# A change to a kernel

A Trainium2 kernel in Tile. Each change is traced through the code before it is run; then its result is given, and at the end why.

## The inputs

From the reference program:

~~~python
D_MODEL = 1024
BATCH = 1
SEQ = 2048
DEPTH = 1
CHUNK = 64
N_MIXERS = 4
N_HEADS = 16
HEAD_DIM = D_MODEL // N_HEADS
SB_BLOCK = 128
GMLP_BLOCK = 128
GMLP_WIDTH = 2 * D_MODEL
GMLP_GROUPS = 8
CONV_WIDTH = 3
BAND_CHUNKS = 8
REL_CLIP = 128
D_FF = -(-8 * D_MODEL // (3 * 256)) * 256
EPS = 1e-6
kernel_name = "hybrid_chunk_causal_trunk"
_drawn_inputs = setup_inputs
def setup_inputs(seed: int = 0) -> dict:
    key = jax.random.key(seed)
    ks = jax.random.split(key, 21)
    na, nb, ncv, nd = (_n_layers_of(m) for m in range(N_MIXERS))
    D = D_MODEL
    nrm = lambda k, shape: jax.random.normal(k, shape, jnp.float32)
    return {
        "x": nrm(ks[0], (BATCH, SEQ, D)),
        "c": nrm(ks[1], (BATCH, D)),
        "ada_w": _dense(ks[2], (DEPTH, D, 6 * D), D, 0.5),
        "ada_b": 0.02 * nrm(ks[3], (DEPTH, 6 * D)),
        "norm_g": 1.0 + 0.1 * nrm(ks[4], (DEPTH, 4, D)),
        "ffn_w_in": _dense(ks[5], (DEPTH, D, 2 * D_FF), D),
        "ffn_w_out": _dense(ks[6], (DEPTH, D_FF, D), D_FF),
        "sb_w_qkv": _dense(ks[7], (na, D, 3 * D), D),
        "sb_w_o": _dense(ks[8], (na, D, D), D),
        "sg_w_in": _dense(ks[9], (nb, D, 2 * GMLP_WIDTH), D),
        "sg_ln_g": 1.0 + 0.1 * nrm(ks[10], (nb, GMLP_WIDTH)),
        "sg_w_s": _dense(ks[11], (nb, GMLP_GROUPS, GMLP_BLOCK, GMLP_BLOCK), GMLP_BLOCK),
        "sg_bias": 1.0 + 0.1 * nrm(ks[12], (nb, GMLP_GROUPS, GMLP_BLOCK)),
        "sg_w_out": _dense(ks[13], (nb, GMLP_WIDTH, D), GMLP_WIDTH),
        "sc_w_in": _dense(ks[14], (ncv, D, 3 * D), D),
        "sc_conv_w": _dense(ks[15], (ncv, CONV_WIDTH, D), CONV_WIDTH),
        "sc_w_out": _dense(ks[16], (ncv, D, D), D),
        "cb_w_qkv": _dense(ks[17], (nd, D, 3 * D), D),
        "cb_rel_bias": 0.5 * nrm(ks[18], (nd, N_HEADS, 2 * REL_CLIP + 1)),
        "cb_w_o": _dense(ks[19], (nd, D, D), D),
    }
def setup_inputs(seed=0):
    import zlib
    import numpy as np
    out = dict(_drawn_inputs(seed))
    spreads = {}
    factors = {}
    for name, (base, spread) in spreads.items():
        noise = np.random.default_rng([zlib.crc32(name.encode()), seed]).standard_normal(out[name].shape)
        drawn = base * np.exp(spread * noise) if base else spread * noise
        out[name] = __import__('jax').numpy.asarray(drawn.astype(out[name].dtype))
    for name, factor in factors.items():
        out[name] = (out[name] * factor).astype(out[name].dtype)
    return out
~~~

## The kernel

This version passes the check below. Parts that the changes do not touch are left out, as marked.

~~~python
# ... lines 1 to 4 stand in the diff
from concourse.masks import make_identity
from concourse._compat import with_exitstack
F32 = mybir.dt.float32
F32R = mybir.dt.float32r
AF = mybir.ActivationFunctionType
ALU = mybir.AluOpType
PSUM = bass.MemoryType.PSUM
DRAM = bass.MemoryType.DRAM
P = 128
D = 1024
S = 2048
KC = D // P
NH = 16
HD = 64
NPAIR = NH // 2
BT = 512
NB = S // BT
FF = 2816
FC = FF // P
# ... lines 24 to 27 left out
RATE = (NPAIR * NB - AHEAD) / (NPAIR * (48 + 32 * DIAG_WEIGHT) - 24 - 8 * DIAG_WEIGHT)
VGAP = 2
BUFS = {
    "ht": 5, "whl": 4, "qt": 3, "kt": 7, "v": 7, "aT": 4, "qkn": 2, "wraw": 2,
    "tmp": 4, "w": 3, "a": 10,
}
ORDER_IN_SLOT = [
# ... lines 35 to 41 left out
def f32(ap):
    return ap.bitcast(F32)
@with_exitstack
def hybrid_trunk_kernel(
# ... lines 46 to 55 left out
    win: bass.AP,
    wout: bass.AP,
    out: bass.AP,
):
    nc = tc.nc
    const = ctx.enter_context(tc.tile_pool(name="const", bufs=1))
    dram = ctx.enter_context(tc.tile_pool(name="dram", bufs=1, space=DRAM))
# ... lines 63 to 67 left out
    nc.vector.memset(ones, 1.0)
    mhalf = const.tile([P, 1], F32, name="mhalf")
    nc.vector.memset(mhalf, -0.5)
    g_eff = const.tile([P, 2, KC], F32, name="g_eff")
    shift = const.tile([P, 2, KC], F32, name="shift")
    c_act = const.tile([P, KC], F32, name="c_act")
    b_cols = const.tile([P, 4, KC], F32, name="b_cols")
    gc = const.tile([P, 2, KC], F32, name="gc")
    gate_rows = dram.tile([2, P, D], F32, name="gate_rows")
# ... lines 77 to 83 stand in the diff
        ms = pool.tile([P, 1], F32, name=f"{tag}_ms", tag="rms_ms", bufs=4)
        nc.vector.tensor_scalar(ms, ssq, 1.0 / D, EPS, op0=ALU.mult, op1=ALU.add)
# ... lines 86 to 95 stand in the diff
    ops = ctx.enter_context(tc.tile_pool(name="ops", bufs=2, space=PSUM))
    pps = ctx.enter_context(tc.tile_pool(name="pps", bufs=2, space=PSUM))
    ctx.enter_context(
        tc.manual_schedule(
            engines={nc.tensor.engine, nc.scalar.engine, nc.vector.engine, nc.gpsimd.engine}
        )
    )
    weights, keys, values, queries = {}, {}, {}, {}
    raws = {}
    def load_weights(p, t):
        raw = att.tile([P, KC, P], F32, name=f"wr{p}_{t}", tag="wraw", bufs=BUFS["wraw"])
        nc.sync.dma_start(raw, wqkv[p, t])
        raws[p, t] = raw
    def split_weights(p, t):
        raw = raws.pop((p, t))
        hl = att.tile([P, 2, KC, P], F32R, name=f"w{p}_{t}", tag="whl", bufs=BUFS["whl"])
        nc.scalar.copy(hl[:, 0], raw)
        nc.gpsimd.tensor_tensor(hl[:, 1], raw, f32(hl[:, 0]), op=ALU.subtract)
        weights[p, t] = hl
    def ada_load(seg, half, k0, n, tag, bufs):
        w = att.tile([P, n, BT], F32, name=f"aw{seg}_{half}_{k0}", tag=tag, bufs=bufs)
        nc.sync.dma_start(w, ada_w[seg, half, :, k0 : k0 + n])
        return w
    def ada_add(acc, w, k0, i, first):
        k = k0 + i
        scale = c_act[:, k : k + 1]
        if first:
            nc.vector.tensor_scalar(acc, w[:, i], scale, None, op0=ALU.mult)
        else:
            nc.vector.scalar_tensor_tensor(acc, w[:, i], scale, acc, op0=ALU.mult, op1=ALU.add)
    def ada_cols(sums, ps, half):
        for j in range(4):
            k = half * 4 + j
            for n, acc in enumerate(sums):
                nc.tensor.matmul(
                    ps[:, k : k + 1], acc[:, j * P : (j + 1) * P], ones[:, 0:1],
                    start=n == 0, stop=n == len(sums) - 1,
                )
    def ada_done(seg, ps, which, ks=slice(0, KC)):
        if seg % 3 == 0:
            nc.vector.tensor_tensor(
                shift[:, which, ks], ps, b_cols[:, 2 * which, ks], op=ALU.add
            )
            return
        sc = att.tile([P, KC], F32, name=f"sc{which}_{ks.start}", tag="sc", bufs=1)[:, ks]
        nc.vector.tensor_tensor(sc, ps, b_cols[:, 2 * which + 1, ks], op=ALU.add)
# ... lines 142 to 148 stand in the diff
            if len(loaded) < len(chunks):
                loaded.append(ada_load(*chunks[len(loaded)], n, tag, BUFS[tag]))
        for _ in range(ahead):
            load()
        for at, (seg, half, k0) in enumerate(chunks):
            if ahead == 0 or at == 0:
                if ahead == 0:
                    load()
# ... lines 157 to 163 stand in the diff
            if ahead:
                load()
            if k0 + n < KC:
                continue
            for _ in range(3):
                yield
# ... lines 170 to 176 stand in the diff
                    yield
                nc.vector.tensor_tensor(rows[:, 0], ps, rows[:, 0], op=ALU.add)
                nc.vector.tensor_tensor(rows[:, 0], rows[:, 0], rows[:, 1], op=ALU.mult)
                nc.sync.dma_start(gate_rows[g, :, half * BT : (half + 1) * BT], rows[:, 0])
            else:
                ada_cols([acc], ps, half)
                yield
                sl = slice(4 * half, 4 * half + 4)
                ada_done(seg, ps[:, sl], 1, sl)
            yield
    x_tiles, x_norm, x_rstd = {}, {}, {}
    def x_load(b):
        for i in range(4):
            r0 = b * BT + i * P
            xt = att.tile([P, D], F32, name=f"x{b}_{i}", tag="v", bufs=BUFS["v"])
            nc.sync.dma_start(xt, x[r0 : r0 + P])
            x_tiles[b, i] = xt
    def x_square(b, i):
        xn = att.tile([P, D], F32, name=f"xn{b}_{i}", tag="kt", bufs=BUFS["kt"])
        x_norm[b, i] = xn
        x_rstd[b, i] = rms_scale(att, x_tiles[b, i], f"n0_{b}_{i}", junk=xn)
    def x_scale(b, i):
        nc.vector.tensor_scalar(
            x_norm[b, i], x_tiles.pop((b, i)), x_rstd.pop((b, i)), None, op0=ALU.mult
        )
    def x_turn(b, k):
        pt = tps.tile([P, BT], F32, name=f"xT{b}_{k}", tag="t")
        for i in range(4):
            nc.tensor.transpose(
                pt[:, i * P : (i + 1) * P], x_norm[b, i][:, k * P : (k + 1) * P], ident
            )
        return pt
    def modulate(hl, pt, which, k, name, how="aap"):
        full = att.tile([P, BT], F32, name=name, tag="tmp", bufs=BUFS["tmp"])
        gain, add = g_eff[:, which, k : k + 1], shift[:, which, k : k + 1]
        if how[0] == "a":
            nc.scalar.activation(full, pt, AF.Identity, bias=add, scale=gain)
        else:
            nc.vector.tensor_scalar(full, pt, gain, add, op0=ALU.mult, op1=ALU.add)
        if how[1] == "a":
            nc.scalar.copy(hl[:, 0], full)
        else:
            nc.vector.tensor_copy(hl[:, 0], full)
        eng = nc.gpsimd if how[2] == "p" else nc.vector
        eng.tensor_tensor(hl[:, 1], full, f32(hl[:, 0]), op=ALU.subtract)
    def h_load(p, b):
        h = []
        for k2 in range(KC // 2):
            ht = att.tile([P, 2, 2, BT], F32R, name=f"ht{p}_{b}_{k2}", tag="ht", bufs=BUFS["ht"])
            nc.sync.dma_start(f32(ht), h_s[b][:, 2 * k2 : 2 * k2 + 2])
            h += [ht[:, 0], ht[:, 1]]
        return h
    def project(p, b):
        h = h_load(p, b) if p > 0 else []
        begun = (p, b) == (0, 0)
        def first_norm(k):
            if k >= KC or begun:
                return
            if k % 2 == 0:
                ht = att.tile([P, 2, 2, BT], F32R, name=f"ht{p}_{b}_{k // 2}", tag="ht", bufs=BUFS["ht"])
                h.extend([ht[:, 0], ht[:, 1]])
                tiles.append(ht)
            modulate(h[k], x_turn(b, k), 0, k, f"hf{b}_{k}", HOW[b])
            if k % 2 == 1:
                nc.sync.dma_start(h_s[b][:, k - 1 : k + 1], f32(tiles[-1]))
        tiles = []
# ... lines 243 to 245 left out
        def product(t):
            w = weights[p, t]
            if begun:
                acc = first_acc[t]
            else:
                acc = pps.tile([P, BT], F32, name=f"pj{p}_{b}_{t}", tag="pj")
            ahead = b == NB - 1 and p + 1 < NPAIR
            for k in range(KC):
                if p == 0 and t == 1:
                    first_norm(k + 2)
                    if k == 0 and 0 < b < NB - 1:
                        x_load(b + 1)
                if p == 0 and t == 0 and 0 < b < NB - 1 and k >= 4:
                    x_square(b + 1, k - 4)
                if p == 0 and t == 2 and 0 < b < NB - 1 and k < 4:
                    x_scale(b + 1, k)
                if ahead and k == 0:
                    load_weights(p + 1, t)
                if ahead and k == 6:
                    split_weights(p + 1, t)
                if not begun:
                    mm3(acc, (w[:, 0, k], w[:, 1, k]), (h[k][:, 0], h[k][:, 1]), k == 0, k == KC - 1)
                yield
            return acc
        def split(acc, tag):
            hl = att.tile([P, 2, BT], F32R, name=f"{tag}n{p}_{b}", tag="qkn", bufs=BUFS["qkn"])
            nc.scalar.copy(hl[:, 0], acc)
            nc.vector.tensor_tensor(hl[:, 1], acc, f32(hl[:, 0]), op=ALU.subtract)
            return hl
        n = split((yield from product(1)), "k")
        kt = att.tile([P, 2, BT], F32R, name=f"kt{p}_{b}", tag="kt", bufs=BUFS["kt"])
        for e in range(2):
            for part in range(2):
# ... lines 279 to 283 left out
        qt = att.tile([P, 2, 2, BT], F32R, name=f"qt{p}_{b}", tag="qt", bufs=BUFS["qt"])
# ... lines 285 to 290 left out
        acc = yield from product(2)
        vT = att.tile([P, BT], F32, name=f"vT{p}_{b}", tag="tmp", bufs=BUFS["tmp"])
        nc.scalar.copy(vT, acc)
        for _ in range(VGAP):
            yield
        pt = pps.tile([P, 4, 2, HD], F32, name=f"vt{p}_{b}", tag="pj")
# ... lines 297 to 311 left out
    slices = 3 * KC + VGAP
# ... lines 313 to 331 left out
        for part in range(2):
# ... lines 333 to 351 left out
    def break_sticks(i, r):
        p, e, qb, sc = units[i]
        left, rest, a, n = sticks.pop((i, r))
# ... lines 355 to 372 left out
    def turn(i, j):
        p, e, qb, sc = units[i]
        rb0 = j if sc == qb else 0
        pt = tps.tile([P, BT], F32, name=f"t{i}_{j}", tag="t")
# ... lines 377 to 381 left out
    def split_high(i, j):
        p, e, qb, sc = units[i]
        t0 = j * P if sc == qb else 0
        pt = turned[i, j]
        if i >= whole_from:
            full = att.tile([P, BT], F32, name=f"aT{i}_{j}", tag="aT", bufs=BUFS["aT"])
# ... lines 388 to 391 left out
        hl = att.tile([P, 2, BT], F32R, name=f"aT{i}_{j}", tag="aT", bufs=BUFS["aT"])
        nc.scalar.copy(hl[:, 0, t0:], pt[:, t0:])
        halves[i, j] = hl, t0
    def split_low(i, j):
        if i >= whole_from:
            return
        hl, t0 = halves[i, j]
        pt = turned.pop((i, j))
        nc.vector.tensor_tensor(
            hl[:, 1, t0:], pt[:, t0:], f32(hl[:, 0, t0:]), op=ALU.subtract
        )
    def weigh_values(i, j):
        p, e, qb, sc = units[i]
        hl, t0 = halves.pop((i, j))
        if sc == qb and j == 0:
            accs[p, e, qb] = ops.tile([P, BT], F32, name=f"o{p}_{e}_{qb}", tag="o")
        acc = accs[p, e, qb]
        lhs = values[p, sc][:, j, e].rearrange("p a d -> p (a d)")
        if i >= whole_from:
            parts = [(f32(lhs), hl[:, t0:])]
        else:
            parts = [(lhs, hl[:, part, t0:]) for part in range(2)]
        for part, (vals, moving) in enumerate(parts):
            nc.tensor.matmul(
                acc[:, t0:], vals, moving,
                start=sc == qb and j == 0 and part == 0,
                stop=sc == 0 and j == 3 and part == len(parts) - 1,
            )
        if sc == 0 and j == 3:
            o = att.tile([P, BT], F32, name=f"os{p}_{e}_{qb}", tag="tmp", bufs=BUFS["tmp"])
            nc.scalar.copy(o, acc)
            for part in range(2):
                nc.sync.dma_start(
                    o_s[qb][part, p, e * HD : (e + 1) * HD], o[part * HD : (part + 1) * HD]
# ... lines 426 to 429 left out
    nc.scalar.activation(c_act, c_act, AF.Silu)
# ... lines 431 to 440 left out
    for k in range(KC):
        pt = x_turn(0, k)
        xT = att.tile([P, BT], F32, name=f"xTs{k}", tag="a", bufs=BUFS["a"])
        nc.scalar.copy(xT, pt)
        turned_x.append(xT)
    first_acc = {
        1: pps.tile([P, BT], F32, name="pj0_0_1", tag="pj"),
        0: pps.tile([P, BT], F32, name="pj0_0_0", tag="pj"),
        2: ops.tile([P, BT], F32, name="pj0_0_2", tag="o"),
    }
    first_h, stores = [], []
    for half in range(2):
        ks = slice(4 * half, 4 * half + 4)
        sums = {}
        for seg in (0, 1):
            sums[seg] = [
                att.tile([P, BT], F32, name=f"aacc{seg}_{half}_{o}", tag=tag, bufs=BUFS[tag])
                for o, tag in enumerate(("w", "a") if seg else ("w", "w"))
            ]
            for k0 in range(0, KC, 4):
                tag = "ht" if (half, seg, k0) == (1, 1, 4) else "qt"
                w = ada_load(seg, half, k0, 4, tag, BUFS[tag])
                for i in range(4):
                    ada_add(sums[seg][i % 2], w, k0, i, k0 + i < 2)
        for seg in (0, 1):
            ps = zps.tile([P, BT], F32, name=f"acol{seg}_{half}", tag="z")
            ada_cols(sums[seg], ps, half)
            ada_done(seg, ps[:, ks], 0, ks)
# ... lines 469 to 473 left out
        for k in range(4 * half, 4 * half + 4):
            if k % 2 == 0:
                ht = att.tile([P, 2, 2, BT], F32R, name=f"ht0_0_{k // 2}", tag="ht", bufs=BUFS["ht"])
                first_h += [ht[:, 0], ht[:, 1]]
            modulate(first_h[k], turned_x[k], 0, k, f"hf0_{k}", FIRST_HOW[half])
            if k % 2 == 1:
                stores.append((h_s[0][:, k - 1 : k + 1], f32(ht)))
# ... lines 481 to 485 left out
            for i in range(4):
                x_scale(1, i)
        for k in range(4 * half, 4 * half + 4):
            for t in (1, 0, 2):
                w = weights[0, t]
                mm3(
                    first_acc[t], (w[:, 0, k], w[:, 1, k]),
                    (first_h[k][:, 0], first_h[k][:, 1]), k == 0, k == KC - 1,
# ... lines 494 to 502 stand in the diff
        now += 1
        for steps_left in list(beside):
            if next(steps_left, True):
                beside.remove(steps_left)
        while True:
            due = sorted(t for t in tasks if t[0] <= now)
            if not due:
                break
            tasks.remove(due[0])
            due[0][2](*due[0][3])
    banks = {"x": [(pps, "pj"), (pps, "pj"), (zps, "z"), (zps, "z")],
             "y": [(tps, "t"), (tps, "t"), (ops, "o"), (ops, "o")]}
    def bank(side, i, name):
        pool, tag = banks[side][i]
        return pool.tile([P, BT], F32, name=name, tag=tag)
    HALVES = [slice(0, BT), slice(BT, D)]
    def mean_square(ssq, tag):
        ms = att.tile([P, 1], F32, name=f"{tag}_ms", tag="rms_ms", bufs=4)
        nc.vector.tensor_scalar(ms, ssq[0], 1.0 / D, EPS, op0=ALU.mult, op1=ALU.add)
        ms2 = att.tile([P, 1], F32, name=f"{tag}_ms2", tag="rms_ms2", bufs=4)
        nc.vector.scalar_tensor_tensor(ms2, ssq[1], 1.0 / D, ms, op0=ALU.mult, op1=ALU.add)
# ... lines 524 to 526 left out
    def sum_squares(src, tag):
        junk = att.tile([P, BT], F32, name=f"{tag}_junk", tag="tmp", bufs=BUFS["tmp"])
        ssq = att.tile([P, 1], F32, name=f"{tag}_ssq", tag="rms_ssq", bufs=10)
        nc.scalar.activation(junk, src, AF.Square, accum_out=ssq)
        return ssq
    x1_tiles, x1_norm, y_ps, y_gated, y_ssq, y_rstd = {}, {}, {}, {}, {}, {}
    def x1_load(b, i):
        r0 = b * BT + i * P
        xt = att.tile([P, D], F32, name=f"xr{b}_{i}", tag="aT", bufs=BUFS["aT"])
        nc.sync.dma_start(xt, x[r0 : r0 + P])
        x1_tiles[b, i] = xt
    def y_square(b, i, half):
        acc = y_ps.pop((b, i, half))
        y_ssq[b, i, half] = sum_squares(acc, f"y{b}_{i}_{half}")
        t = att.tile([P, BT], F32, name=f"yt{b}_{i}_{half}", tag="a", bufs=BUFS["a"])
        nc.vector.tensor_tensor(t, acc, gate[half], op=ALU.mult)
        y_gated[b, i, half] = t
    def y_norm(b, i):
        y_rstd[b, i] = mean_square([y_ssq.pop((b, i, h)) for h in range(2)], f"y{b}_{i}")
    def x1_add(b, i):
        rstd, x1 = y_rstd.pop((b, i)), x1_tiles[b, i]
        for half, sl in enumerate(HALVES):
            nc.vector.scalar_tensor_tensor(
                x1[:, sl], y_gated.pop((b, i, half)), rstd, x1[:, sl], op0=ALU.mult, op1=ALU.add
            )
        r0 = b * BT + i * P
        nc.sync.dma_start(x1_s[r0 : r0 + P], x1)
    def x1_square(b, i):
        ssq = [sum_squares(x1_tiles[b, i][:, sl], f"x1{b}_{i}_{h}") for h, sl in enumerate(HALVES)]
        y_rstd[b, i] = mean_square(ssq, f"x1{b}_{i}")
    def x1_scale(b, i):
        rstd, x1 = y_rstd.pop((b, i)), x1_tiles.pop((b, i))
        for half, sl in enumerate(HALVES):
# ... lines 560 to 571 stand in the diff
            c0 = (k % 4) * P
# ... lines 573 to 586 stand in the diff
        nc.sync.dma_start(parts, o_s[b][:, k].rearrange("a p t -> p a t"))
        o_parts[b, k] = parts
    O_TAGS = [["kt"] * 3 + ["v"] * 3 + ["qkn"] * 2, ["kt"] * 4 + ["v"] * 4]
    def o_add(b, k):
        parts = o_parts.pop((b, k))
        o = att.tile([P, BT], F32, name=f"of{b}_{k}", tag="tmp", bufs=BUFS["tmp"])
        nc.vector.tensor_tensor(o, parts[:, 0], parts[:, 1], op=ALU.add)
        o_sum[b, k] = o
    def o_prep(b, k):
        o = o_sum.pop((b, k))
        tag = O_TAGS[b % 2][k]
        hl = att.tile([P, 2, BT], F32R, name=f"ohl{b}_{k}", tag=tag, bufs=BUFS[tag])
        nc.scalar.copy(hl[:, 0], o)
        nc.gpsimd.tensor_tensor(hl[:, 1], o, f32(hl[:, 0]), op=ALU.subtract)
        o_split[b, k] = hl
    w_o, wo_raw = {}, {}
    def wo_load(k):
        raw = att.tile([P, D], F32, name=f"wor{k}", tag="wraw", bufs=BUFS["wraw"])
        nc.sync.dma_start(raw, wo[k])
        wo_raw[k] = raw
    def wo_split(k):
        raw = wo_raw.pop(k)
        tag = "ht" if k < 5 else "whl"
        hl = att.tile([P, 2, D], F32R, name=f"wo{k}", tag=tag, bufs=BUFS[tag])
        nc.vector.tensor_copy(hl[:, 0], raw)
        nc.gpsimd.tensor_tensor(hl[:, 1], raw, f32(hl[:, 0]), op=ALU.subtract)
# ... lines 613 to 633 left out
    last = max(d for _, d in ORDER_IN_SLOT)
    weight = 0.0
    ahead_of_wo = lead_in()
    for s in range(4 * len(units) + last):
        if s % 4 == 0 and s // 4 < len(units):
            p, e, qb, sc = units[s // 4]
            project_to(slices * (steps.index((p, qb)) + 1) + 1)
        if s >= LATE_FROM and s % LATE_STEP == 0:
            next(late, None)
        if done == slices * len(steps) and s % WO_STEP == 0:
            next(ahead_of_wo, None)
        for stage, delay in ORDER_IN_SLOT:
            if stage == "proj":
                i = min(s // 4, len(units) - 1)
                weight += DIAG_WEIGHT if units[i][2] == units[i][3] else 1.0
                project_to(slices * AHEAD + weight * RATE * slices)
            elif 0 <= s - delay < 4 * len(units):
                stages[stage](*divmod(s - delay, 4))
    gate = []
    for half, sl in enumerate(HALVES):
        gate.append(att.tile([P, BT], F32, name=f"gate0_{half}", tag="w", bufs=BUFS["w"]))
        nc.sync.dma_start(gate[half], gate_rows[0, :, sl])
# ... lines 656 to 681 stand in the diff
        raw = raw_out.pop((b, half, g))
        hl = att.tile([P, 2, 2, BT], F32R, name=f"w2{b}_{half}_{g}", tag="ht", bufs=BUFS["ht"])
# ... lines 684 to 693 stand in the diff
            for half, sl in enumerate(HALVES):
                y_ps[b, i, half] = bank("x", 2 * (i % 2) + half, f"y{b}_{i}_{half}")
                for k in range(KC):
                    ts = slice(i * P, (i + 1) * P)
                    mm3(
                        y_ps[b, i, half], (o_split[b, k][:, 0, ts], o_split[b, k][:, 1, ts]),
                        (w_o[k][:, 0, sl], w_o[k][:, 1, sl]), k == 0, k == KC - 1,
                    )
                    tick()
                    n = 16 * i + 8 * half + k
                    if b + 1 < NB and n % 4 == 0 and n < 48:
                        if n // 4 < KC:
                            o_load(b + 1, n // 4)
                        if 2 <= n // 4 < KC + 2:
                            o_add(b + 1, n // 4 - 2)
                        if 3 <= n // 4 < KC + 3:
# ... lines 710 to 719 stand in the diff
            after(10, x1_square, b, i)
# ... lines 721 to 741 stand in the diff
        y = att.tile([P, BT], F32, name=f"ys{b}_{i}_{half}", tag="a", bufs=BUFS["a"])
        nc.vector.tensor_tensor(y, acc, gate2[half], op=ALU.mult)
        ys[b, i, half] = y
    def y2_norm(b, i):
# ... lines 746 to 752 stand in the diff
        rstd, t = end_rstd.pop((b, i)), x1_end.pop((b, i))
        for half, sl in enumerate(HALVES):
            y = ys.pop((b, i, half))
            nc.vector.scalar_tensor_tensor(
                t[:, sl], y, rstd, t[:, sl], op0=ALU.mult, op1=ALU.add
            )
# ... lines 759 to 766 stand in the diff
        ts = slice(i * P, (i + 1) * P)
# ... lines 768 to 818 stand in the diff
                for f in (2 * g, 2 * g + 1):
                    for i in range(4):
                        add_out(b, half, f, i)
                    if f % 2 == 0:
# ... lines 823 to 835 stand in the diff
                        add_out(b, half, f, i)
                    after(1, y2_take, b, half, i)
                    after(1, y2_norm, b, i)
                    after(3, finish_tokens, b, i)
                continue
            for i in range(4):
                after(1 + i, y2_take, b, half, i)
# ... lines 843 to 849 stand in the diff
    import numpy as np
    import concourse.bacc as bacc
    from concourse.bass_utils import run_bass_kernel_spmd as run
    get = lambda n: np.asarray(inputs[n])
    cols = lambda a: a.reshape(-1, KC, P).transpose(2, 0, 1)
    bias = get("ada_b")[0].reshape(6, D)
    gains = get("norm_g")[0]
    laid = {
# ... lines 858 to 860 left out
        "ada_b_cols": cols(bias[[0, 1, 3, 4]]),
        "g_cols": cols(gains[[0, 2]]),
        "gate_consts": np.stack([bias[[2, 5]], gains[[1, 3]]]).reshape(2, 2, 2, BT).transpose(1, 2, 0, 3),
        "wqkv": get("sb_w_qkv")[0].reshape(KC, P, 3, NPAIR, P).transpose(3, 2, 1, 0, 4),
        "wo": get("sb_w_o")[0].reshape(KC, P, D),
        "win": get("ffn_w_in")[0].reshape(KC, P, 2, FC, P).transpose(3, 1, 2, 0, 4),
        "wout": get("ffn_w_out")[0].reshape(FC // 2, 2, P, 2, BT).transpose(3, 0, 2, 1, 4),
    }
    nc = bacc.Bacc("TRN2", target_bir_lowering=False, num_devices=1, dynamic_dma_scratch_size=1024)
    arrays, args = {}, []
    for name, a in laid.items():
        a = np.ascontiguousarray(a)
        arrays[f"in_{name}"] = a
        args.append(
            nc.dram_tensor(f"in_{name}", a.shape, mybir.dt.from_np(a.dtype), kind="ExternalInput").ap()
        )
    args.append(nc.dram_tensor("out", (S, D), F32, kind="ExternalOutput").ap())
    with tile.TileContext(nc) as tc:
        hybrid_trunk_kernel(tc, *args)
    r = run(nc, [arrays], core_ids=[0])
    return r.results[0]["out"].reshape(1, S, D)
~~~

## The check

Each version is built for the chip and then run in the instruction-level simulator with its race detector on. The run must end, and the outputs must be finite and agree with the reference within bounds. A version can fail by a data race, a semaphore race, a deadlock, NaN or inf, wrong values, a read of memory that it has not written, or a refusal by the build. The simulator fills memory that was never written with NaN and refuses most reads of bytes that still belong to an earlier tile. Tile gives a tile its slot at its first write; tiles of one tag take their slots in the order in which the code first writes them, while other ready work may be reordered; a deadlock over slots is found when the kernel is built.

## Change 1, to the kernel above

~~~diff
--- before.py
+++ after.py
@@ -1,4 +1,5 @@
 from contextlib import ExitStack
+from itertools import count
 import concourse.bass as bass
 import concourse.tile as tile
 from concourse import mybir
@@ -77,7 +78,9 @@
     h_s = [dram.tile([P, KC, 2, BT], F32, name=f"h_s{b}") for b in range(NB)]
     o_s = [dram.tile([2, NPAIR, P, BT], F32, name=f"o_s{b}") for b in range(NB)]
     x1_s = dram.tile([S, D], F32, name="x1_s")
-    h2_s = [dram.tile([P, KC, 2, BT], F32, name=f"h2_s{b}") for b in range(NB)]
+    h2_s = [dram.tile([P, KC, BT], F32, name=f"h2_s{b}") for b in range(NB)]
+    h2_t = [dram.tile([P, 4, KC // 2, BT], F32, name=f"h2_t{s}") for s in range(NB // 2)]
+    act_s = [dram.tile([P, FC, 2, BT], F32, name=f"act_s{b}") for b in range(NB)]
     def rms_scale(pool, src, tag, junk):
         ssq = pool.tile([P, 1], F32, name=f"{tag}_ssq", tag="rms_ssq", bufs=10)
         nc.scalar.activation(junk, src, AF.Square, accum_out=ssq)
@@ -86,10 +89,10 @@
         rstd = pool.tile([P, 1], F32, name=f"{tag}_rstd", tag="rms_rstd", bufs=4)
         nc.gpsimd.tensor_tensor(rstd, ms, mhalf, op=ALU.pow)
         return rstd
-    def mm3(acc, lhs, rhs, first, last):
-        nc.tensor.matmul(acc, lhs[0], rhs[0], start=first, stop=False)
-        nc.tensor.matmul(acc, lhs[0], rhs[1], start=False, stop=False)
-        nc.tensor.matmul(acc, lhs[1], rhs[0], start=False, stop=last)
+    def mm3(acc, lhs, rhs, first, last, **kw):
+        nc.tensor.matmul(acc, lhs[0], rhs[0], start=first, stop=False, **kw)
+        nc.tensor.matmul(acc, lhs[0], rhs[1], start=False, stop=False, **kw)
+        nc.tensor.matmul(acc, lhs[1], rhs[0], start=False, stop=last, **kw)
     att = ctx.enter_context(tc.tile_pool(name="att", bufs=2))
     zps = ctx.enter_context(tc.tile_pool(name="zps", bufs=2, space=PSUM))
     tps = ctx.enter_context(tc.tile_pool(name="tps", bufs=2, space=PSUM))
@@ -142,7 +145,7 @@
         nc.vector.scalar_tensor_tensor(
             g_eff[:, which, ks], sc, 1.0, gc[:, which, ks], op0=ALU.add, op1=ALU.mult
         )
-    def late_modulation(segs, tag, n, ahead, waits, pool, ptag):
+    def late_modulation(segs, tag, n, ahead, waits, pool, ptag, acc_tag="tmp", rows_tag="wraw"):
         chunks = [(seg, half, k0) for seg in segs for half in range(2) for k0 in range(0, KC, n)]
         loaded = []
         def load():
@@ -157,7 +160,7 @@
                 for _ in range(waits):
                     yield
             if k0 == 0:
-                acc = att.tile([P, BT], F32, name=f"aacc{seg}_{half}", tag="tmp", bufs=BUFS["tmp"])
+                acc = att.tile([P, BT], F32, name=f"aacc{seg}_{half}", tag=acc_tag, bufs=BUFS[acc_tag])
             for i in range(n):
                 ada_add(acc, loaded[at], k0, i, k0 + i == 0)
                 yield
@@ -170,7 +173,7 @@
             ps = pool.tile([P, BT], F32, name=f"ap{seg}_{half}", tag=ptag)
             if seg in (2, 5):
                 g = seg // 3
-                rows = att.tile([P, 2, BT], F32, name=f"gr{g}_{half}", tag="wraw", bufs=BUFS["wraw"])
+                rows = att.tile([P, 2, BT], F32, name=f"gr{g}_{half}", tag=rows_tag, bufs=BUFS[rows_tag])
                 nc.sync.dma_start(rows, gate_consts[g : g + 1, half].to_broadcast((P, 2, BT)))
                 nc.tensor.matmul(ps, ones, acc, start=True, stop=True)
                 for _ in range(3):
@@ -494,9 +497,10 @@
                 )
     late = late_modulation((2,), "wraw", 2, 0, 3, pps, "pj")
     tasks = []
+    serial = count()
     now = 0
     def after(slices, fn, *args):
-        tasks.append((now + slices, len(tasks), fn, args))
+        tasks.append((now + slices, next(serial), fn, args))
     beside = []
     def tick():
         nonlocal now
@@ -560,12 +564,6 @@
             n = att.tile([P, BT], F32, name=f"x1n{b}_{i}_{half}", tag="a", bufs=BUFS["a"])
             nc.vector.tensor_scalar(n, x1[:, sl], rstd, None, op0=ALU.mult)
             x1_norm[b, i, half] = n
-    h2 = {b: [] for b in range(NB)}
-    def h2_tile(b, k2):
-        tag = "qt" if k2 < 3 else "whl"
-        ht = att.tile([P, 2, 2, BT], F32R, name=f"h2t{b}_{k2}", tag=tag, bufs=BUFS[tag])
-        h2[b] += [ht[:, 0], ht[:, 1]]
-        return ht
     def h2_turn(b, k):
         pt = tps.tile([P, BT], F32, name=f"h2T{b}_{k}", tag="t")
         for i in range(4):
@@ -573,14 +571,11 @@
             nc.tensor.transpose(
                 pt[:, i * P : (i + 1) * P], x1_norm[b, i, k // 4][:, c0 : c0 + P], ident
             )
-        if b == 0:
-            if k % 2 == 0:
-                h2_tile(b, k // 2)
-            modulate(h2[b][k], pt, 1, k, f"h2f{b}_{k}")
-        else:
-            hl = att.tile([P, 2, BT], F32R, name=f"h2{b}_{k}", tag="aT", bufs=BUFS["aT"])
-            modulate(hl, pt, 1, k, f"h2f{b}_{k}")
-            nc.sync.dma_start(h2_s[b][:, k], f32(hl))
+        full = att.tile([P, BT], F32, name=f"h2f{b}_{k}", tag="tmp", bufs=BUFS["tmp"])
+        nc.scalar.activation(
+            full, pt, AF.Identity, bias=shift[:, 1, k : k + 1], scale=g_eff[:, 1, k : k + 1]
+        )
+        nc.sync.dma_start(h2_s[b][:, k], full)
     o_parts, o_sum, o_split = {}, {}, {}
     def o_load(b, k):
         parts = att.tile([P, 2, BT], F32, name=f"op{b}_{k}", tag="wraw", bufs=BUFS["wraw"])
@@ -656,26 +651,107 @@
     for step in ahead_of_wo:
         pass
     x1_load(0, 0)
-    raw_in, w_in, raw_out, w_out = {}, {}, {}, {}
-    def in_load(b, f):
-        if (b, f) == (0, 0):
-            raw = []
-            for t in range(2):
-                raw.append(att.tile([P, KC, P], F32, name=f"wir0_0_{t}", tag="wraw", bufs=BUFS["wraw"]))
-                nc.sync.dma_start(raw[t], win[f, :, t])
+    H4 = KC // 2
+    PRODUCTS = [1, 5, 6, 3, 7, 2, 4]
+    PAIRS = [(1, 5), (6, 3), (7, 2), (4,)]
+    RIGHT_TAGS = [
+        ("kt", "kt"), ("kt", "v"), ("v", "v"), ("qt",), ("qt",), ("qt",),
+        ("kt", "kt"), ("kt", "kt"), ("v", "v"), ("v", "v"),
+        ("whl",), ("whl",), ("whl",), ("whl",),
+    ]
+    sums_t = {}
+    def sums_load(s, kt):
+        if s == 0:
+            t = att.tile([P, 4, BT], F32, name=f"ts{s}_{kt}", tag="qt", bufs=BUFS["qt"])
+            parts = t[:, 0:2], t[:, 2:4]
         else:
-            both = att.tile([P, 2, KC, P], F32, name=f"wir{b}_{f}", tag="whl", bufs=BUFS["whl"])
-            nc.sync.dma_start(both, win[f])
-            raw = [both[:, 0], both[:, 1]]
-        raw_in[b, f] = raw
-    def in_split(b, f, t):
-        raw = raw_in[b, f][t]
-        hl = att.tile([P, 2, KC, P], F32R, name=f"wi{b}_{f}_{t}", tag="ht", bufs=BUFS["ht"])
-        nc.scalar.copy(hl[:, 0], raw)
-        nc.vector.tensor_tensor(hl[:, 1], raw, f32(hl[:, 0]), op=ALU.subtract)
-        w_in[b, f, t] = hl
+            parts = [
+                att.tile([P, 2, BT], F32, name=f"ts{s}_{kt}_{j}", tag="aT", bufs=BUFS["aT"])
+                for j in range(2)
+            ]
+        for j, part in enumerate(parts):
+            nc.sync.dma_start(part, h2_s[2 * s + j].rearrange("p (h k) t -> p k h t", h=2)[:, kt])
+        sums_t[s, kt] = parts
+    def sums_make(s, kt):
+        (r0, r1), sub = sums_t[s, kt], ALU.subtract
+        nc.gpsimd.tensor_tensor(r1[:, 1], r1[:, 1], r1[:, 0], op=sub)
+        nc.gpsimd.tensor_tensor(r1[:, 0], r1[:, 0], r0[:, 0], op=sub)
+        nc.gpsimd.tensor_tensor(r0[:, 0], r1[:, 1], r0[:, 0], op=ALU.add)
+        nc.gpsimd.tensor_tensor(r0[:, 1], r0[:, 1], r0[:, 0], op=sub)
+    def sums_store(s, kt):
+        r0, r1 = sums_t.pop((s, kt))
+        nc.sync.dma_start(h2_t[s][:, 0:2, kt], r0)
+        nc.sync.dma_start(h2_t[s][:, 2:4, kt], r1)
+    def right_source(s, product, k2):
+        lo, hi = slice(2 * k2, 2 * k2 + 2), slice(H4 + 2 * k2, H4 + 2 * k2 + 2)
+        return {
+            1: h2_s[2 * s][:, lo], 2: h2_s[2 * s][:, hi], 3: h2_s[2 * s + 1][:, hi],
+            4: h2_t[s][:, 1, lo], 5: h2_t[s][:, 2, lo], 6: h2_t[s][:, 0, lo], 7: h2_t[s][:, 3, lo],
+        }[product]
+    right_raw, right = {}, {}
+    def right_load(s, m):
+        product, k2 = PRODUCTS[m // 2], m % 2
+        src = right_source(s, product, k2)
+        if s == 0:
+            raw = att.tile([P, 2, BT], F32, name=f"rr{s}_{m}", tag="aT", bufs=BUFS["aT"])
+            nc.sync.dma_start(raw, src)
+            right_raw[s, m] = [raw[:, 0], raw[:, 1]]
+            return
+        right_raw[s, m] = []
+        for j in range(2):
+            raw = att.tile([P, BT], F32, name=f"rr{s}_{m}_{j}", tag="a", bufs=BUFS["a"])
+            nc.sync.dma_start(raw, src[:, j])
+            right_raw[s, m].append(raw)
+    def right_split(s, m):
+        raw = right_raw.pop((s, m))
+        product, k2 = PRODUCTS[m // 2], m % 2
+        tags = RIGHT_TAGS[m]
+        if len(tags) == 2:
+            parts = [
+                att.tile([P, 2, BT], F32R, name=f"r{s}_{m}_{j}", tag=t, bufs=BUFS[t])
+                for j, t in enumerate(tags)
+            ]
+        else:
+            t = att.tile([P, 2, 2, BT], F32R, name=f"r{s}_{m}", tag=tags[0], bufs=BUFS[tags[0]])
+            parts = [t[:, 0], t[:, 1]]
+        for j, hl in enumerate(parts):
+            nc.scalar.copy(hl[:, 0], raw[j])
+            nc.vector.tensor_tensor(hl[:, 1], raw[j], f32(hl[:, 0]), op=ALU.subtract)
+            right[s, product, 2 * k2 + j] = hl
+    groups = [(s, f) for s in range(NB // 2) for f in range(FC)]
+    left_raw, left_sum, left = {}, {}, {}
+    def left_load(n):
+        for t, tag in enumerate(("wraw", "qkn")):
+            raw = att.tile([P, KC, P], F32, name=f"wi{n}_{t}", tag=tag, bufs=BUFS[tag])
+            nc.sync.dma_start(raw, win[groups[n][1], :, t])
+            left_raw[n, t] = raw
+    def left_make(n, pair):
+        g, u = left_raw[n, 0], left_raw[n, 1]
+        g_lo, g_hi, u_lo, u_hi = g[:, :H4], g[:, H4:], u[:, :H4], u[:, H4:]
+        tag = "whl" if (n, pair) == (0, 0) else "ht"
+        hl = att.tile([P, 2, 2, H4, P], F32R, name=f"l{n}_{pair}", tag=tag, bufs=BUFS[tag])
+        def summed(name, a, b, op):
+            t = att.tile([P, H4, P], F32, name=f"ls{n}_{name}", tag="tmp", bufs=BUFS["tmp"])
+            nc.gpsimd.tensor_tensor(t, a, b, op=op)
+            left_sum[n, name] = t
+            return t
+        sources = {
+            1: lambda: g_lo,
+            5: lambda: summed(5, u_lo, u_hi, ALU.add),
+            6: lambda: summed(6, left_sum.pop((n, 5)), g_lo, ALU.subtract),
+            3: lambda: summed(3, g_hi, left_sum.pop((n, 6)), ALU.subtract),
+            7: lambda: summed(7, g_lo, u_lo, ALU.subtract),
+            2: lambda: g_hi,
+            4: lambda: u_hi,
+        }
+        for j, product in enumerate(PAIRS[pair]):
+            src = sources[product]()
+            nc.scalar.copy(hl[:, j, 0], src)
+            nc.vector.tensor_tensor(hl[:, j, 1], src, f32(hl[:, j, 0]), op=ALU.subtract)
+            left[n, product] = hl[:, j]
+    w_out, raw_out = {}, {}
     def out_load(b, half, g):
-        raw = att.tile([P, 2, BT], F32, name=f"w2r{b}_{half}_{g}", tag="whl", bufs=BUFS["whl"])
+        raw = att.tile([P, 2, BT], F32, name=f"w2r{b}_{half}_{g}", tag="qt", bufs=BUFS["qt"])
         nc.sync.dma_start(raw, wout[half, g])
         raw_out[b, half, g] = raw
     def out_split(b, half, g):
@@ -684,10 +760,13 @@
         nc.scalar.copy(hl[:, 0], raw)
         nc.vector.tensor_tensor(hl[:, 1], raw, f32(hl[:, 0]), op=ALU.subtract)
         w_out[b, half, g] = hl
-    def h2_load(b):
-        for k2 in range(KC // 2):
-            ht = h2_tile(b, k2)
-            nc.sync.dma_start(f32(ht), h2_s[b][:, 2 * k2 : 2 * k2 + 2])
+    ACT_TAGS = ["kt"] * 7 + ["v"] * 7 + ["aT"] * 4 + ["qkn"] * 2 + ["wraw"] * 2
+    act = {}
+    def act_load(b, f):
+        tag = ACT_TAGS[f]
+        hl = att.tile([P, 2, BT], F32R, name=f"act{b}_{f}", tag=tag, bufs=BUFS[tag])
+        nc.sync.dma_start(f32(hl), act_s[b][:, f])
+        act[b, f] = hl
     beside.append(late_modulation((3, 4), "qt", 4, 3, 3, ops, "o"))
     for b in range(NB):
         for i in range(4):
@@ -710,10 +789,21 @@
                             o_prep(b + 1, n // 4 - 3)
                     if n % 16 == 8 and (b, i) != (NB - 1, 3):
                         x1_load(*divmod(4 * b + i + 1, 4))
-                    if b == NB - 1 and i == 3 and half == 1 and k in (2, 4):
-                        in_split(0, 0, k // 2 - 1)
-                    if b == NB - 1 and i == 0 and n == 8:
-                        in_load(0, 0)
+                    if b == NB - 2 and n >= 44 and n % 5 == 4:
+                        kt = (n - 44) // 5
+                        sums_load(0, kt)
+                        after(8, sums_make, 0, kt)
+                        after(14, sums_store, 0, kt)
+                    if b == NB - 1:
+                        if n == 2:
+                            left_load(0)
+                        if n == 12:
+                            left_load(1)
+                        if n % 8 == 4 and n < 56:
+                            right_load(0, n // 8)
+                            after(6, right_split, 0, n // 8)
+                        if n == 46:
+                            left_make(0, 0)
                 after(1, y_square, b, i, half)
             after(2, y_norm, b, i)
             after(7, x1_add, b, i)
@@ -721,21 +811,7 @@
             after(16, x1_scale, b, i)
         for k in range(KC):
             after(19 + H2_STEP * k, h2_turn, b, k)
-    act, gu, w2acc, ys, ys_ssq, x1_end, end_rstd = {}, {}, {}, {}, {}, {}, {}
-    ACT_TAGS = ["kt"] * 7 + ["v"] * 7 + ["aT"] * 4 + ["qkn"] * 2 + ["wraw"] * 2
-    gate_sg, gate_full = {}, {}
-    def act_silu(b, f):
-        sg = att.tile([P, BT], F32, name=f"sg{b}_{f}", tag="tmp", bufs=BUFS["tmp"])
-        nc.scalar.activation(sg, gu.pop((b, f, 0)), AF.Silu)
-        gate_sg[b, f] = sg
-    def act_mult(b, f):
-        full = att.tile([P, BT], F32, name=f"af{b}_{f}", tag="a", bufs=BUFS["a"])
-        nc.vector.tensor_tensor(full, gu.pop((b, f, 1)), gate_sg.pop((b, f)), op=ALU.mult)
-        tag = ACT_TAGS[f]
-        hl = att.tile([P, 2, BT], F32R, name=f"act{b}_{f}", tag=tag, bufs=BUFS[tag])
-        nc.scalar.copy(hl[:, 0], full)
-        nc.vector.tensor_tensor(hl[:, 1], full, f32(hl[:, 0]), op=ALU.subtract)
-        act[b, f] = hl
+    w2acc, ys, ys_ssq, x1_end, end_rstd = {}, {}, {}, {}, {}
     def y2_take(b, half, i):
         acc = w2acc.pop((b, half, i))
         ys_ssq[b, i, half] = sum_squares(acc, f"ys{b}_{i}_{half}")
@@ -746,7 +822,7 @@
         end_rstd[b, i] = mean_square([ys_ssq.pop((b, i, h)) for h in range(2)], f"ys{b}_{i}")
     def x1_reload(b, i):
         r0 = b * BT + i * P
-        t = att.tile([P, D], F32, name=f"xe{b}_{i}", tag="v", bufs=BUFS["v"])
+        t = att.tile([P, D], F32, name=f"xe{b}_{i}", tag="whl", bufs=BUFS["whl"])
         nc.sync.dma_start(t, x1_s[r0 : r0 + P])
         x1_end[b, i] = t
     def finish_tokens(b, i):
@@ -759,8 +835,6 @@
         r0 = b * BT + i * P
         nc.sync.dma_start(out[r0 : r0 + P], t)
     gate2 = []
-    side = "x"
-    other = {"x": "y", "y": "x"}
     GO = FC // 2
     def add_out(b, half, f, i):
         hl = w_out[b, half, f // 2][:, :, f % 2]
@@ -768,51 +842,111 @@
         mm3(w2acc[b, half, i], (act[b, f][:, 0, ts], act[b, f][:, 1, ts]),
             (hl[:, 0], hl[:, 1]), f == 0, f == FC - 1)
         tick()
+    def keep(src, name, tag):
+        t = att.tile([P, BT], F32, name=name, tag=tag, bufs=BUFS[tag])
+        nc.scalar.copy(t, src)
+        return t
+    def put_act(s, f, j, full):
+        hl = att.tile([P, 2, BT], F32R, name=f"ao{s}_{f}_{j}", tag="aT", bufs=BUFS["aT"])
+        nc.scalar.copy(hl[:, 0], full)
+        nc.gpsimd.tensor_tensor(hl[:, 1], full, f32(hl[:, 0]), op=ALU.subtract)
+        nc.sync.dma_start(act_s[2 * s + j][:, f], f32(hl))
+    got = {}
+    def taken(n, product, banks_of):
+        s, f = groups[n]
+        x, y, w = banks_of
+        if product == 1:
+            got[n, 1] = keep(x, f"p1_{n}", "a")
+        elif product == 5:
+            got[n, 5] = keep(y, f"p5_{n}", "w")
+        elif product == 6:
+            got[n, 6] = keep(x, f"p6_{n}", "w")
+        elif product == 3:
+            gate1 = got[n, 6]
+            nc.vector.tensor_tensor(gate1, y, gate1, op=ALU.add)
+            nc.scalar.activation(gate1, gate1, AF.Silu)
+        elif product == 7:
+            up1 = got[n, 5]
+            nc.vector.tensor_tensor(up1, x, up1, op=ALU.add)
+        elif product == 2:
+            gate0 = got[n, 1]
+            nc.vector.tensor_tensor(gate0, w, gate0, op=ALU.add)
+            nc.scalar.activation(gate0, gate0, AF.Silu)
+            gate1, up1 = got[n, 6], got.pop((n, 5))
+            nc.gpsimd.tensor_tensor(gate1, gate1, up1, op=ALU.mult)
+        else:
+            full = got.pop((n, 1))
+            nc.vector.tensor_tensor(full, x, full, op=ALU.mult)
+            put_act(s, f, 1, got.pop((n, 6)))
+            put_act(s, f, 0, full)
+    left_make(0, 1)
+    for m in range(7, 10):
+        right_load(0, m)
+    for n, (s, f) in enumerate(groups):
+        banks_of = [bank("x", at, f"s{at}_{n}") for at in (n % 2, 2, 3)]
+        at_end = f == FC - 1
+        if (s, f) == (0, 8):
+            beside.append(late_modulation((5,), "a", 1, 3, 8, ops, "o", "a", "aT"))
+        for at, product in enumerate(PRODUCTS):
+            acc = banks_of[{1: 0, 6: 0, 7: 0, 4: 0, 5: 1, 3: 1, 2: 2}[product]]
+            for k in range(H4):
+                hl, r = left[n, product], right[s, product, k]
+                mm3(acc, (hl[:, 0, k], hl[:, 1, k]), (r[:, 0], r[:, 1]),
+                    k == 0 and product in (1, 5, 2), k == H4 - 1, skip_group_check=True)
+                tick()
+                t = 4 * at + k
+                if n == 0:
+                    if t in (0, 4):
+                        left_make(0, 2 + t // 4)
+                    if t % 2 == 0 and t < 14:
+                        right_split(0, 7 + t // 2)
+                        if 10 + t // 2 < 14:
+                            right_load(0, 10 + t // 2)
+                if t == 3 and n + 2 < len(groups):
+                    left_load(n + 2)
+                if n + 1 < len(groups) and t % 8 == 2:
+                    left_make(n + 1, t // 8)
+                if s == 0 and 3 <= f < 3 + H4:
+                    if t == 5:
+                        sums_load(1, f - 3)
+                    if t == 17:
+                        sums_make(1, f - 3)
+                    if t == 25:
+                        sums_store(1, f - 3)
+                if s == 0 and at_end and t >= 2 and t % 2 == 0:
+                    m = t // 2 - 1
+                    right_load(1, m)
+                if s == 0 and at_end and t >= 8 and t % 2 == 0:
+                    right_split(1, t // 2 - 4)
+                if s == 1 and f == 0 and t < 8 and t % 2 == 0:
+                    right_split(1, 10 + t // 2)
+                    if t == 0:
+                        right_load(1, 13)
+                if n + 1 == len(groups):
+                    if t == 13:
+                        out_load(0, 0, 0)
+                    if t == 15:
+                        out_load(0, 0, 1)
+                    if t == 23:
+                        out_split(0, 0, 0)
+                    if t in (6, 7, 8):
+                        act_load(0, t - 6)
+            after(1, taken, n, product, banks_of)
+    for half, sl in enumerate(HALVES):
+        gate2.append(att.tile([P, BT], F32, name=f"gate1_{half}", tag="w", bufs=BUFS["w"]))
+        nc.sync.dma_start(gate2[half], gate_rows[1, :, sl])
+    for f in range(3, FC):
+        act_load(0, f)
     for b in range(NB):
-        if b == 0:
-            in_load(0, 1)
-        for f in range(FC):
-            for t in range(2):
-                acc = bank(side, 2 * (f % 2) + t, f"gu{b}_{f}_{t}")
-                gu[b, f, t] = acc
-                hl = w_in.pop((b, f, t))
-                for k in range(KC):
-                    mm3(acc, (hl[:, 0, k], hl[:, 1, k]), (h2[b][k][:, 0], h2[b][k][:, 1]),
-                        k == 0, k == KC - 1)
-                    tick()
-                    if k == 1 and t == 0:
-                        if f + 2 < FC:
-                            in_load(b, f + 2)
-                        elif f + 2 == FC:
-                            out_load(b, 0, 0)
-                        else:
-                            out_load(b, 0, 1)
-                    if k == 4:
-                        if f + 1 < FC:
-                            in_split(b, f + 1, t)
-                        elif t == 1:
-                            out_split(b, 0, 0)
-            after(1, act_silu, b, f)
-            after(2, act_mult, b, f)
-            if b == 0 and f == 1:
-                beside.append(late_modulation((5,), "ht", 4, 0, 8, ops, "o"))
-            if b == 0 and f == 12:
-                assert not beside
-                for half, sl in enumerate(HALVES):
-                    gate2.append(att.tile([P, BT], F32, name=f"gate1_{half}", tag="w", bufs=BUFS["w"]))
-                    nc.sync.dma_start(gate2[half], gate_rows[1, :, sl])
-        if b + 1 < NB:
-            h2_load(b + 1)
         for half in range(2):
-            use = other[side] if half == 0 else side
             for i in range(4):
-                w2acc[b, half, i] = bank(use, i, f"y2{b}_{half}_{i}")
+                w2acc[b, half, i] = bank("yx"[half], i, f"y2{b}_{half}_{i}")
             for g in range(GO):
                 n = half * GO + g
                 if n + 2 < 2 * GO:
                     out_load(b, *divmod(n + 2, GO))
                 elif b + 1 < NB:
-                    in_load(b + 1, n + 2 - 2 * GO)
+                    out_load(b + 1, 0, n + 2 - 2 * GO)
                 closing = b == NB - 1 and half == 1
                 if closing and g >= GO - 2:
                     continue
@@ -823,13 +957,15 @@
                         if n + 1 < 2 * GO:
                             out_split(b, *divmod(n + 1, GO))
                         elif b + 1 < NB:
-                            in_split(b + 1, 0, 0)
+                            out_split(b + 1, 0, 0)
                     elif closing and g == GO - 3:
                         out_split(b, half, GO - 1)
-                    elif n + 1 == 2 * GO and b + 1 < NB:
-                        in_split(b + 1, 0, 1)
+                    if half == 1 and b + 1 < NB and f >= 1:
+                        act_load(b + 1, f - 1)
                 if half == 1 and 5 <= g < 9:
                     x1_reload(b, g - 5)
+            if half == 1 and b + 1 < NB:
+                act_load(b + 1, FC - 1)
             if closing:
                 for i in range(4):
                     for f in range(FC - 4, FC):
@@ -843,7 +979,6 @@
         for i in range(4) if b + 1 < NB else ():
             after(5, y2_norm, b, i)
             after(10 + 2 * i, finish_tokens, b, i)
-        side = other[side]
     while tasks:
         tick()
 def kernel(**inputs):
~~~

### Trace

1. Hunks in order.
- `count` import; `serial` replaces `len(tasks)` as the tie-break.
- DRAM: `h2_s` becomes `[P, KC, BT]`; new `h2_t`, `act_s`.
- `mm3` passes `**kw`.
- `late_modulation` takes `acc_tag`, `rows_tag`.
- `h2_tile` goes; `h2_turn` stores plain fp32 through tag `tmp`.
- New `sums_*`, `right_*`, `left_*` (tags qt, aT, a, kt, v, whl, ht, wraw, qkn, tmp); `out_load` moves to qt; `act_load` reads `act_s`.
- Output-projection loop calls these for b = 2 and b = 3.
- `act_silu` and `act_mult` go; `x1_reload` moves to whl.
- New seven-product loop on banks pj, pj, z, z; `taken`, `put_act`.
- Final loop: fixed banks `"yx"[half]`, prefetch of `act`.

2. Algebra. Let a, b be the low and high halves of block 0, and c, d those of block 1. `sums_make` leaves r1[1] = d−c, r1[0] = c−a, r0[0] = d−c+a, r0[1] = b−d+c−a. `h2_t` index 0..3 holds r0[0], r0[1], r1[0], r1[1].
- P1 = g_lo·a, P2 = g_hi·b, P3 = (g_hi−S6)·d, P4 = u_hi·(b−d+c−a).
- P5 = (u_lo+u_hi)(c−a), P6 = S6(d−c+a) with S6 = u_lo+u_hi−g_lo, P7 = (g_lo−u_lo)(d−c).
- Bank x runs P1, +P6, +P7, +P4; y runs P5, +P3; w holds P2.
- gate0 = P2+P1 is right.
- gate1 = P1+P6+P5+P3: the a terms give g_lo+S6−u_lo−u_hi = 0; c gives −S6+u_lo+u_hi = g_lo; d gives g_hi. Right.
- up1 = P1+P6+P7+P5: a gives 0; c gives u_lo; d gives S6+g_lo−u_lo = u_hi. Right.
- up0 = P1+P6+P7+P4: a gives u_lo; b gives u_hi; c gives −S6−g_lo+u_lo+u_hi = 0; d gives 0. The sums match.

3. Reads between accumulations. `after(1, taken...)` fires at the tick after the next product's first `mm3`. Does that product write the bank being read? The bank order is x, y, x, y, x, w, x, and the next group's P1 uses the other pj tile. Consecutive products never share a bank, so each read sees the intended partial sum. The Trainium skill, "PSUM — Partial Sum Buffer", states that a synchronised read mid-group is allowed and that the last-matmul flag clears nothing. Each tile is a whole bank started once, so the written-bits hold.

4. PSUM slots. Each group takes one pj tile and two z tiles. The y tile is last read in `taken(n, 3)` and w in `taken(n, 2)` at t = 24, before group n+1 writes them. x alternates over two pj slots. No cycle forms here.

5. `h2_s` before `sums_load(0, kt)`. In b = 2 the loads come at n = 44, 49, 54, 59, so kt = 0..3, reading k = kt and kt+4 of blocks 0 and 1. `h2_turn(1, k)` fires 19 + `H2_STEP`·k ticks into b = 2. kt = 0 needs k = 4 by tick 44, and kt = 3 needs k = 7 by tick 59, so `H2_STEP` ≤ 5. Its value is in lines left out.

6. `h2_t[0]` before `right_load`. The store for kt fires 14 ticks after its load: ticks 58 and 63 of b = 2, then, counting 64 ticks per block, n ≈ 4 and n ≈ 9 of b = 3. m = 0, 1 read `h2_s[0]`. The first `h2_t` read is m = 2 at n = 20. All four stores precede it.

7. qt slots (3) in b = 2. The generator for segments 3 and 4 uses qt, but `h2_turn(0, ·)` needs its results by b = 1, so it is finished. `ts0_0..2` fill the slots at n = 44, 49, 54; `ts0_3` at n = 59 needs `ts0_0`, stored at tick 58. In b = 3, r0_3..5 take qt after all stores.

8. kt and v slots (7 each) in b = 3. `O_TAGS[1]` holds 4 kt and 4 v for `o_split[3]` to the end of the block. Splits m = 0, 1, 2 add kt 2+1 and v 1+2, for 7 and 7. m = 6 loads at n = 52; its split fires at tick 58 and wants two more kt. Those free only after the last matmul of b = 3 (i = 3, half = 1), five ticks later. Can those matmuls run while ScalarE waits on `r0_6`? They need z banks 2 and 3, whose earlier tiles were released by `y_square(3, 1, ·)`, long before. The bank for half 1 needs nothing later than tick 58 from ScalarE. `y_square(3,3,0)` fires at tick 57. The wait is a stall, and k = 0, 1 release the slots. The final totals are kt 2+1+2+2 = 7, v 1+2+2+2 = 7, qt 3.

9. whl slots (4). `w_o[5..7]` hold three until b = 3 ends. `l0_0` takes the fourth at n = 46. m = 10..13 split in group 0 at t = 6, 8, 10, 12, since `7 + t // 2` = 10..13. The first three take the `w_o` slots. m = 13 at t = 12 needs `l0_0`, last read by P5 at t = 7, so it is free. P2 (m = 10, 11) starts at t = 20. The splits m = 7, 8, 9 at t = 0, 2, 4 precede P3 at t = 12 and P7 at t = 16.

10. aT slots (4) at the end of b = 3. `x1_load(3, 3)` writes `xr3_3` at n = 40. `x1_scale(3, i)` fires 16 ticks after row i ends, at ticks 32, 48, 64, 80. So `xr3_2` lives to tick 64 and `xr3_3` to tick 80, which is t = 15 of group 0. `rr0_6` is read at tick 58. After the loop, at tick 64, `xr3_2` has been scaled. Then `right_load(0, 7..9)` write three aT tiles, and with `xr3_3` that makes 4. At t = 0 `right_split(0, 7)` frees one before `right_load(0, 10)`, and each later trip frees one and takes one; m = 13 loads at t = 6. The first `put_act` comes at t = 0 of group 1. The count never passes 4.

11. w slots (3). `gate[0]` and `gate[1]` are last read by `y_square(3,3,0)` and `y_square(3,3,1)`, at ticks 57 and 65. `p5` and `p6` come later, two per group; `p6_n` is freed at t = 0 of the next group. This fits.

12. s = 1 turnover. In the last group of s = 0 the loads are m = 0..12 at t = 2..26, and the splits m = 0..9 at t = 8..26. m = 0 at t = 8 takes two kt freed by P1. m = 1 at t = 10 takes kt and v, both freed by P1. m = 3 at t = 14 needs qt: r0_3 is free after t = 7. m = 6, 7 at t = 20, 22 follow P3; m = 8, 9 follow P7. Raw tiles in tag a: the load precedes the split in each tick, so four m, or 8 tiles, plus `p1` make 9 of 10. At t = 0 of the next group, `p1_21` is consumed by `taken`. The segment-5 generator began at f = 8 and needs about 2·(8·9+7) = 158 ticks, so it ends near f = 14.

13. Last group. `act_load(0, 0..2)` at t = 6..8 need kt: r1_0 (two) and r1_1 (one) are free after t = 3. `out_load` at t = 13, 15 takes qt, free after P5 and P6. `act_load(0, 3..21)` fill kt, v, aT, qkn and wraw, written before the ticks resume. But `taken(43, 4)` is still pending and fires at the first tick of the final loop. By then `act0_14..17` occupy all four aT slots in code order. `put_act(1, 21, 1, ...)` then allocates `ao` in aT after them.

14. Does that close? `ao1_21_1` needs `act0_14` released. Its last reader is `add_out(0, 1, 14, i)` in half 1, far ahead in TensorE's order. The blocked writer is `nc.scalar.copy(hl[:, 0], full)`, traced right after the first `add_out`. Under `manual_schedule` the four compute engines are taken to keep code order. Behind that copy on ScalarE sits `out_split(0, 0, 1)`, traced after f = 0, whose copy the matmuls of g = 1 need. TensorE cannot pass f = 2 without it, so f = 14 of half 1 is never reached. The chain is ScalarE `ao` copy → slot of `act0_14` → matmuls of half 1 → `w_out[0,0,1]` → ScalarE behind the copy. Tiles of one tag are first written in code order, so `ao` cannot overtake the four loads.

15. Weighing. The algebra, banks and earlier slot counts close. The aT cycle of steps 13–14 follows from printed lines and holds on any schedule that keeps ScalarE's order. The `H2_STEP` question would only show at run time, after the build. The forecast is a slot deadlock found when the kernel is built.

Verdict before the run: it deadlocks (chance of passing: 10 in 100).

### Result

The version deadlocked.

~~~text
DeadlockException: Deadlock detected!
Tile act1_20_26991 (needed by I-26992, InstDMACopy from kernel.py::768) is waiting for a slot of tag 'wraw' of pool 'att' (bufs=2); all of that tag's slots are held by act0_20_26264, act0_21_26266.
Tile ao1_21_1_26278 (needed by I-26279, InstTensorCopy from kernel.py::851) is waiting for a slot of tag 'aT' of pool 'att' (bufs=4); all of that tag's slots are held by act0_14_26252, act0_15_26254, act0_16_26256, act0_17_26258.
Tile w2r0_0_4_26339 (needed by I-26340, InstDMACopy from kernel.py::755) is waiting for a slot of tag 'qt' of pool 'att' (bufs=3); all of that tag's slots are held by w2r0_0_1_26179, w2r0_0_2_26272, w2r0_0_3_26310.
Tile act1_0_26653 (needed by I-26654, InstDMACopy from kernel.py::768) is waiting for a slot of tag 'kt' of pool 'att' (bufs=7); all of that tag's slots are held by act0_0_26140, act0_1_26145, act0_2_26152, act0_3_26230, act0_4_26232, act0_5_26234, act0_6_26236.
Tile act1_7_26771 (needed by I-26772, InstDMACopy from kernel.py::768) is waiting for a slot of tag 'v' of pool 'att' (bufs=7); all of that tag's slots are held by act0_10_26244, act0_11_26246, act0_12_26248, act0_13_26250, act0_7_26238, act0_8_26240, act0_9_26242.
Tile act1_18_26958 (needed by I-26959, InstDMACopy from kernel.py::768) is waiting for a slot of tag 'qkn' of pool 'att' (bufs=2); all of that tag's slots are held by act0_18_26260, act0_19_26262.
Tile xe1_0_27594 (needed by I-27595, InstDMACopy from kernel.py::826) is waiting for a slot of tag 'whl' of pool 'att' (bufs=4); all of that tag's slots are held by xe0_0_26820, xe0_1_26855, xe0_2_26890, xe0_3_26925.
If the tiles on a line above must be live at the same time, raise bufs= for their tag or give some of them another tag.
  line 1013, in kernel: with tile.TileContext(nc) as tc:
~~~

## Trying a fix

Steps 13 and 14 found it: `ao1_21_1` waits for tag `aT` (bufs=4), held by `act0_14` to `act0_17`. The repair must put `taken(43, 4, ...)` ahead of those loads in code order, so its call is made directly.

~~~diff
--- before.py
+++ after.py
@@ -932,5 +932,8 @@
                     if t in (6, 7, 8):
                         act_load(0, t - 6)
-            after(1, taken, n, product, banks_of)
+            if (n + 1, product) == (len(groups), 4):
+                taken(n, product, banks_of)
+            else:
+                after(1, taken, n, product, banks_of)
     for half, sl in enumerate(HALVES):
         gate2.append(att.tile([P, BT], F32, name=f"gate1_{half}", tag="w", bufs=BUFS["w"]))
~~~

Both last `ao` tiles are now first written before `act0_14`, and only their stores to `act_s` hold their slots, so the four loads can follow. The other lines of the message wait behind this one. In the final loop `act`, `qt`, `ht` and `whl` counts close. What remains is run-time: `H2_STEP`, in lines left out, must let `h2_turn(1, 7)` come before `sums_load(0, 3)`, and the rounding of the seven-product sums must stay within bounds. Chance of passing: 80 in 100.

The patched version passed the check.

The run confirms the slot cycle and its cure. The run was not on a chip. The cause says "The repair must put `taken(43, 4, ...)` ahead of those loads". That is too strong: a tag such as `whl` for the last two `ao` tiles looks possible too, though untested. The patch gives up the one-tick delay of the last `taken`. The forecast's `H2_STEP` condition rested on left-out lines; the pass answers it here.

## Why change 1 failed

The check states that tiles of one tag are first written in code order; a slot frees only after the last use of its tile. A prefetch that fills a tag must therefore not stand in front of a pending writer on an in-order engine whose later work the holders' last readers need. Before the change no `act_load` existed: `act_mult` wrote each `act` tile from the products themselves, and no `ao` tile shared `aT` with them.

On a chip. The build stops while the instructions are being ordered, so no program exists and nothing reaches a chip.

The trace in hindsight. Steps 13 and 14 decided it, and they hold. Two steps held a false count, neither of which touched the verdict. Step 8 said that the two `kt` slots for `r0_6` free only five ticks after its split; `o_split[3, 0]` and `o_split[3, 1]` are last read at n = 56 and 57, before the split at n = 58. Step 12 gave the segment-5 generator 158 ticks; with `ahead` = 3 the `waits` loop runs only at `at == 0`, so it needs 8 + 2·15 = 38 ticks and ends in f = 9, not near f = 14. Step 5 rested on the left-out `H2_STEP`; the patched version keeps those lines and passed, so that doubt is settled for the simulator. Step 14 leaned on the assumption that `manual_schedule` keeps ScalarE's code order; the deadlock is consistent with it. The same pass supports the algebra of step 2 and the conclusions on slots in steps 7 to 12.

To carry over. When a prefetch placed between two loops fills every slot of a tag with long-lived tiles, list the deferred tasks still pending at that point. If one allocates in that tag from an in-order engine, check whether the holders' last readers need later work from that engine.
